# A change to a kernel

A Trainium2 kernel in raw Bass. Each change is traced through the code before it is run; then its result is given, and at the end why.

## The inputs

From the reference program:

~~~python
D_MODEL = 1024
BATCH = 1
SEQ = 512
DEPTH = 2
N_MIXERS = 2
SB_HEADS = 16
SB_HEAD_DIM = D_MODEL // SB_HEADS
Q_BLOCK = 128
HG_EXPAND = 128
HG_HEADS = D_MODEL // HG_EXPAND
HG_KEY_DIM = HG_EXPAND
HG_VAL_DIM = D_MODEL // HG_HEADS
HG_CHUNK = 64
D_FF = 4 * D_MODEL
N_SB = (DEPTH + N_MIXERS - 1) // N_MIXERS
N_HG = DEPTH // N_MIXERS
EPS = 1e-6
CHUNK = 64
CONV_K = 4
GLA_HEADS = 4
GLA_DK = 64
GLA_DV = 128
GLA_QK = GLA_HEADS * GLA_DK
GLA_WIDTH = GLA_HEADS * GLA_DV
GLA_GATE_RANK = 16
GLA_GATE_TEMP = 16.0
DIFF_HEADS = 4
DIFF_DH = 64
DIFF_DV = 2 * DIFF_DH
DIFF_QK = DIFF_HEADS * 2 * DIFF_DH
DIFF_WIDTH = DIFF_HEADS * DIFF_DV
MIX_WIDTH = GLA_WIDTH + DIFF_WIDTH
GLA_CONV_WIDTH = 2 * GLA_QK + GLA_WIDTH
SPLIT_SIZES = (GLA_QK, GLA_QK, GLA_WIDTH, GLA_GATE_RANK, GLA_WIDTH,
               DIFF_QK, DIFF_QK, DIFF_WIDTH, DIFF_WIDTH)
IN_WIDTH = 2 * GLA_QK + 2 * GLA_WIDTH + GLA_GATE_RANK + 2 * DIFF_QK + 2 * DIFF_WIDTH
_drawn_inputs = setup_inputs
def setup_inputs(seed=0):
    out = dict(first_inputs(seed))
    for name, value in second_inputs(seed + 1).items():
        if name != "x":
            out[name + "_2"] = value
    return out
def setup_inputs(seed=0):
    import zlib
    import numpy as np
    out = dict(_drawn_inputs(seed))
    spreads = {}
    factors = {'norm_gains': 2.988,
     'sb_q_gain': 8.0,
     'sb_k_gain': 8.0,
     'hg_norm_gain': 8.0,
     'b_ada_2': 3.701,
     'norm_g_2': 8.0,
     'w_gk_2': 3.286,
     'b_gk_2': 8.0,
     'gla_norm_g_2': 8.0,
     'qn_g_2': 8.0,
     'kn_g_2': 8.0,
     'lam_q1_2': 8.0,
     'lam_k1_2': 8.0,
     'lam_q2_2': 6.952,
     'lam_k2_2': 8.0,
     'diff_norm_g_2': 8.0}
    for name, (base, spread) in spreads.items():
        noise = np.random.default_rng([zlib.crc32(name.encode()), seed]).standard_normal(out[name].shape)
        drawn = base * np.exp(spread * noise) if base else spread * noise
        out[name] = __import__('jax').numpy.asarray(drawn.astype(out[name].dtype))
    for name, factor in factors.items():
        out[name] = (out[name] * factor).astype(out[name].dtype)
    return out
~~~

## The kernel

This version passes the check below. Parts that the changes do not touch are left out, as marked.

~~~python
import math
from contextlib import ExitStack
import numpy as np
import concourse.bass as bass
from concourse import mybir
P = 128
SEQ = 512
D_MODEL = 1024
KT = D_MODEL // P
ST = SEQ // P
D_FF = 4 * D_MODEL
FH = D_FF // 2 // P
# ... lines 13 to 16 left out
DH = 64
# ... lines 18 to 22 left out
GLA_PAIRS = 2
GATE_RANK = 16
MOD_TILES = 3 * KT
# ... lines 26 to 30 left out
AX = mybir.AxisListType
# ... lines 32 to 42 left out
ADA = 3
# ... lines 44 to 52 left out
M_ONES, M_HEADS, M_ID, M_KEEP = range(4)
N_MATS = M_KEEP + ST
# ... lines 55 to 68 left out
VC, NVEC = vector_columns()
class At:
    def __init__(self, rep, j=None, body=0):
        if isinstance(j, int):
            rep, j = rep + j * body, None
        self.rep, self.j, self.body = rep, j, body
    def __add__(self, k):
        return At(self.rep + k, self.j, self.body)
    def of(self, mul, add=0):
        v = self.rep * mul + add
        return v if self.j is None else self.j * (self.body * mul) + v
    @property
    def v(self):
        return self.of(1)
    def map(self, mul, add=0):
        return At(self.rep * mul + add, self.j, self.body * mul)
def build_program(nc, stream, ada_w, x_in, vecs_in, mats_in, lvmask_in, wgk_in, y_out):
    with ExitStack() as ctx:
# ... lines 87 to 90 left out
        def sem(name):
            return ctx.enter_context(nc.semaphore(name))
# ... lines 93 to 96 left out
        w_hi = sb("w_hi", [P, 2, KT, P], F32R)
        w_lo = sb("w_lo", [P, 2, KT, P], F32R)
        a_hi0 = sb("a_hi0", [P, KT, SEQ], F32R)
        a_lo0 = sb("a_lo0", [P, KT, SEQ], F32R)
        vecs = sb("vecs", [P, NVEC], F32)
        mats = sb("mats", [P, N_MATS, P], F32)
        lvmask = sb("lvmask", [P, NL, P], I32)
        mod = sb("mod", [P, 2, MOD_TILES], F32)
        small = sb("small", [P, 32], F32)
        sml = sb("sml", [P, 64], F32)
        acc = sb("acc", [P, SEQ], F32)
        wgk = sb("wgk", [GATE_RANK, 2, 2 * P], F32)
        scr = sb("scr", [P, 17, SEQ], F32)
# ... lines 110 to 116 left out
        ps_g = [psum(f"ps_g{i}", [P, SEQ]) for i in range(2)]
        ps_zt = ctx.enter_context(nc.psum_tensor("ps_zt", [P, 4, SEQ], F32))
        ps_z, ps_t = [ps_zt[:, i] for i in range(3)], ps_zt[:, 3]
        ps_o = psum("ps_o", [P, SEQ])
        ps_s = psum("ps_s", [P, SEQ])
        vecs_in_sem, mats_in_sem, late_in = sem("vecs_in_sem"), sem("mats_in_sem"), sem("late_in")
        x_in_sem = [sem(f"x_in{k}") for k in range(KT)]
        raw_in = [sem(f"raw_in{i}") for i in range(RAW)]
        whi_ready = sem("whi_ready")
        wlo_ready = sem("wlo_ready")
        tile_used = sem("tile_used")
        x_ready = sem("x_ready")
        xsq_ready = sem("xsq_ready")
        acc_ready = sem("acc_ready")
        acc_zero = sem("acc_zero")
        nstat_ready = sem("nstat_ready")
        nln_done = sem("nln_done")
        nrstd_ready = sem("nrstd_ready")
        h_tmp = sem("h_tmp")
        scaled = sem("scaled")
# ... lines 137 to 142 stand in the diff
        def ev(name):
            if name not in s:
                s[name] = sem(name)
            return s[name]
        def vec(name, k=0):
            return vecs[:, VC[name] + k:VC[name] + k + 1]
# ... lines 149 to 158 left out
        def split_hi(act, t):
            act.wait_ge(raw_in[raw_slot(t)], raw_count(t))
            if t.rep >= 2:
                act.wait_ge(tile_used, t.of(1, -1))
            nc.scalar.activation(w_hi[:, t.rep % 2], raw[:, raw_slot(t)], ACT.Copy).then_inc(whi_ready, 1)
        def split_lo(pool, t):
            pool.wait_ge(whi_ready, t.of(1, 1))
            pool.wait_ge(wlo_ready, t.v)
            for i in range(0, KT, 2):
                ks = slice(i, i + 2)
                ins = nc.gpsimd.tensor_tensor(w_lo[:, t.rep % 2, ks], raw[:, raw_slot(t), ks],
                                              w_hi[:, t.rep % 2, ks].bitcast(F32), ALU.subtract)
            ins.then_inc(wlo_ready, 1)
        def split_lo_dve(dve, t):
            dve.wait_ge(whi_ready, t.of(1, 1))
            dve.wait_ge(wlo_ready, t.v)
            nc.vector.tensor_tensor(w_lo[:, t.rep % 2], raw[:, raw_slot(t)], w_hi[:, t.rep % 2].bitcast(F32),
                                    ALU.subtract).then_inc(wlo_ready, 1)
        def gemm(pe, t, o, rhs, kts, first, last, waits=None, free=None):
            pe.wait_ge(whi_ready, t.of(1, 1))
            if free:
                pe.wait_ge(*free)
            bank = ps_g[o % 2]
            for n, (k, kk) in enumerate(kts):
                if waits is not None:
                    waits(pe, k, 0)
                nc.tensor.matmul(bank[:], w_hi[:, t.rep % 2, kk], rhs(k)[0], start=(first and n == 0), stop=False)
            for k, kk in kts:
                if waits is not None:
                    waits(pe, k, 1)
                nc.tensor.matmul(bank[:], w_hi[:, t.rep % 2, kk], rhs(k)[1], start=False, stop=False)
            pe.wait_ge(wlo_ready, t.of(1, 1))
            for n, (k, kk) in enumerate(kts):
                ins = nc.tensor.matmul(bank[:], w_lo[:, t.rep % 2, kk], rhs(k)[0], start=False,
                                       stop=(last and n == len(kts) - 1))
            if kts[-1][1] == KT - 1:
                ins.then_inc(tile_used, 1)
# ... lines 196 to 199 left out
        ALL = [(k, k) for k in range(KT)]
        H1, H2 = ALL[:KT // 2], ALL[KT // 2:]
        def absolute(dst, src):
            return nc.vector.tensor_scalar(dst.bitcast(I32), src.bitcast(I32), 0x7FFFFFFF, None, ALU.bitwise_and)
        def h_buf(n):
            return (a_hi0, a_lo0) if n in (5, 6) else (h_hi, h_lo)
        def early_hi(act, n, k, gain):
            act.activation(h_buf(n)[0][:, k], x[:, k], ACT.Copy, scale=gain(k)).then_inc(hhi_ready, 1)
        def early_lo(dve, n, k, gain):
            dve.wait_ge(hhi_ready, KT * n + k + 1)
            hi, lo = h_buf(n)
            nc.vector.scalar_tensor_tensor(lo[:, k], x[:, k], gain(k), hi[:, k].bitcast(F32), ALU.mult,
                                           ALU.subtract).then_inc(h_ready, 1)
        def rstd_act(act, n, power=-0.5):
            act.wait_ge(nstat_ready, n + 1)
            act.activation(rstd_x, ps_s[:], ACT.Ln, bias=small[:, 0:1], scale=1.0 / D_MODEL).then_inc(nln_done, 1)
            act.wait_ge(nln_done, n + 1)
            act.activation(rstd_x, rstd_x, ACT.Exp, scale=power).then_inc(nrstd_ready, 1)
        def clear_acc(dve, n):
            dve.wait_ge(nstat_ready, n + 1)
            nc.vector.memset(acc[:], 0.0).then_inc(acc_zero, 1)
            dve.wait_ge(acc_zero, n + 2)
        rstd_x = scr[:, 16]
        tmp_x = [scr[:, 14], scr[:, 15]]
        def norm_pe(pe, n):
# ... lines 225 to 228 left out
            nc.tensor.matmul(ps_s[:], mats[:, M_ONES], acc[:], start=True, stop=True).then_inc(nstat_ready, 1)
        def norm_lo(dve, l, k):
            n = 5 + 2 * l
            hi, lo = h_buf(n)
            dve.wait_ge(hhi_ready, KT * n + k + 1)
            nc.vector.scalar_tensor_tensor(lo[:, k], tmp_x[k % 2], mod[:, l, k:k + 1], hi[:, k].bitcast(F32), ALU.add,
                                           ALU.subtract).then_inc(h_ready, 1)
        def norm_tmp(dve, l, k):
            dve.wait_ge(h_ready, KT * (5 + 2 * l) + max(k - 1, 0))
            nc.vector.scalar_tensor_tensor(tmp_x[k % 2], x[:, k], mod[:, l, KT + k:KT + k + 1], rstd_x, ALU.mult,
                                           ALU.mult).then_inc(h_tmp, 1)
        def norm_hi(act, l, k):
            act.wait_ge(h_tmp, KT * l + k + 1)
            act.activation(h_buf(5 + 2 * l)[0][:, k], tmp_x[k % 2], ACT.Identity,
                           bias=mod[:, l, k:k + 1]).then_inc(hhi_ready, 1)
        def h_waits(n):
            return lambda pe, k, term: pe.wait_ge(h_ready if term else hhi_ready, KT * n + k + 1)
        xsq = [scr[:, 12], scr[:, 13]]
        def resid_dve(dve, t, d, r, q, gate=None, squares=True, down=False, nxt=None):
            dve.wait_ge(tile_used, t.of(1, 1))
            xd, bank = x[:, d.v], ps_g[(d if down else t).rep % 2][:]
            if down:
                dve.wait_ge(x_ready, r.v)
                nc.vector.tensor_tensor(tmp_x[0], bank, rstd_x, ALU.mult).then_inc(scaled, 1)
                dve.wait_ge(scaled, r.of(1, 1 - (KT if r.rep < 3 * KT else 2 * KT)))
                nc.vector.tensor_tensor(xd, tmp_x[0], xd, ALU.add).then_inc(x_ready, 1)
            elif gate is None:
                nc.vector.tensor_tensor(xd, bank, xd, ALU.add).then_inc(x_ready, 1)
# ... lines 257 to 306 left out
        class Turn:
# ... lines 308 to 311 left out
            def pe(self, pe, n, src, ready=None, free=None):
# ... lines 313 to 317 left out
                for i in range(ST):
                    ins = nc.tensor.transpose(self.bank[:, i * P:(i + 1) * P], src[:, i * P:(i + 1) * P],
# ... lines 320 to 333 left out
            def act(self, act, n):
                act.wait_ge(self.abs_ready, n.of(1, 1))
                act.activation(self.buf, self.buf, ACT.Exp, scale=-1.0).then_inc(self.exp_done, 1)
                act.wait_ge(self.exp_done, n.of(1, 1))
                act.activation(self.buf, self.buf, ACT.Ln, bias=1.0).then_inc(self.ln_ready, 1)
# ... lines 339 to 347 left out
        Z_SIDE = [0, 1, 1, 0]
# ... lines 349 to 352 left out
        qk_ready, z_ready, abs_ready, e_done, l_ready = (ev("qk_ready"), ev("z_ready"), ev("abs_ready"),
# ... lines 354 to 357 left out
        def unit(a, j, add=0):
            return a.of(ST, Z_ORDER.index(j) + add)
        def att_z(pe, a, j):
# ... lines 361 to 366 left out
            for h in range(2):
                rows = slice(DH * h, DH * h + DH)
                ins = nc.tensor.matmul(z_bank[Z_SIDE[j]][:, h, 0:w], qn[a.rep % 2][rows, P * j:P * j + P],
                                       kn[a.rep % 2][rows, 0:w], start=True, stop=True)
            ins.then_inc(z_ready, 1)
        def att_wt(pe, a, j):
            pe.wait_ge(wexp_ready, unit(a, j, 1))
            for h in range(2):
                for i in range(j + 1):
                    ins = nc.tensor.transpose(z_bank[Z_SIDE[j]][:, h, P * i:P * i + P], e_b[j][:, h, P * i:P * i + P],
                                              mats[:, M_ID])
            ins.then_inc(wt_turned, 1)
        def att_pv(pe, b):
# ... lines 380 to 382 left out
            for i in range(ST):
                for h in range(2):
                    ins = nc.tensor.matmul(ps_o[DH * h:DH * h + DH, P * i:SEQ],
# ... lines 386 to 450 left out
        def att_act(act, g, a, b):
# ... lines 452 to 462 left out
            if g:
                if g.rep == 0:
                    rstd_act(act, 0)
                    act.wait_ge(lam_dot, 1)
                    act.activation(sml[:, 56:60], ps_t[:, 0:4], ACT.Exp).then_inc(csil_act, 1)
# ... lines 468 to 485 left out
        def att_unit_dve(dve, a, j):
# ... lines 487 to 489 left out
            nc.vector.scalar_tensor_tensor(e[:, :, 0:w], z, 0.0, e[:, :, 0:w], ALU.max,
                                           ALU.add).then_inc(sp_ready, 1)
            dve.wait_ge(sp_ready, unit(a, j, 1))
            keep = mats[:, M_KEEP:M_KEEP + ST].rearrange("p i t -> p (i t)")[:, SEQ - w:SEQ]
            for h in range(2):
                back = e[:, h, 0:w][:, ::-1]
                nc.vector.tensor_tensor_scan(back, keep[:, ::-1], back, FAR, ALU.mult, ALU.add).then_inc(sum_ready, 1)
# ... lines 497 to 507 left out
        def att_u_dve(dve, g, i, dst):
            t = g.map(3, i)
            dve.wait_ge(tile_used, t.of(1, 1))
# ... lines 511 to 515 left out
            ins = nc.vector.tensor_tensor(dst, ps_g[t.rep % 2][:], rstd_x, ALU.mult)
            ins.then_inc(au_ready, 1)
# ... lines 518 to 563 left out
        def out_act(act, T, R, Q, squares=True, last=False, nxt=None):
# ... lines 565 to 570 left out
        def out_pool(pool, T, last=False):
            for d in range(KT - 2 if last else KT - 1):
                split_lo(pool, At(T + d + 2))
        def out_dve(dve, T, R, Q, gate=None, squares=True, nxt=None, low=False):
            def step(t, d, r, q):
                resid_dve(dve, t, d, r, q, gate, squares, False, nxt)
                if low and d.rep < KT - 1:
                    split_lo_dve(dve, t + 2)
            out_steps(dve, step, T, R, Q)
        r_b = [scr[:, 8], scr[:, 9]]
        s_b = [scr[:, 10], scr[:, 11]]
# ... lines 582 to 589 stand in the diff
            t0 = T + (quarter // 2) * (FH + 2 * KT) + (quarter % 2) * KT
            return At(t0 + k, j, 4), At((4 * m + quarter) * KT + k, j, 4)
        def before(u):
            return u.of(1, -1 if u.rep >= 2 else 0)
        def quarter_loop(eng, m, quarter):
            if quarter == 0:
                yield from range(KT // 4)
            else:
                with eng.Fori(0, KT // 4) as j:
                    yield j
        def ada_tile(m, quarter, j, k):
            place = quarter * (MOD_TILES // 4) + k
            return At(m * MOD_TILES + place, j, ADA), At(place, j, ADA)
# ... lines 603 to 622 stand in the diff
                if half:
                    pe.wait_ge(x_ready, R + KT)
                for quarter in (2 * half, 2 * half + 1):
                    for j in quarter_loop(pe, m, quarter):
                        for k in range(4):
                            t, u = ffn_tile(m, T, quarter, j, k)
                            if quarter == 0 and j == 0 and k == 0:
                                pe.wait_ge(x_ready, R - 1)
                                gemm(pe, t, k, h_rhs, H1, True, False, h_waits(n), (relu_done, before(u)))
                                norm_pe(pe, n)
# ... lines 633 to 640 stand in the diff
                        t, d, r, q = ffn_down_tile(T, R, Q, half, j, k)
                        pe.wait_ge(a_ready, U + KT)
                        gemm(pe, t, k, a_rhs, ALL, True, False, None, (x_ready, r.of(1, -1)))
# ... lines 644 to 649 stand in the diff
                    for j in quarter_loop(act, m, quarter):
                        for k in range(4):
                            t, u = ffn_tile(m, T, quarter, j, k)
                            if k < ADA:
                                i, _ = ada_tile(m, quarter, j, k)
                                if k == 0:
                                    act.wait_ge(ada_part, i.v)
# ... lines 657 to 661 left out
                            act.wait_ge(tile_used, t.of(1, 1))
                            act.wait_ge(asq_ready, before(u))
                            act.wait_ge(ahi_ready, before(u))
                            act.activation(r_b[k % 2], ps_g[k % 2][:], ACT.Relu).then_inc(relu_done, 1)
# ... lines 666 to 681 left out
        def ffn_pool(pool, m, T, n, R, Q):
            for half in range(2):
                for quarter in (2 * half, 2 * half + 1):
                    for j in quarter_loop(pool, m, quarter):
                        for k in range(4):
                            split_lo(pool, ffn_tile(m, T, quarter, j, k)[0] + 1)
                with pool.Fori(0, KT // 2) as j:
                    for k in range(4):
                        split_lo(pool, ffn_down_tile(T, R, Q, half, j, 0)[0] + (k + 1))
# ... lines 691 to 696 stand in the diff
                    for j in quarter_loop(dve, m, quarter):
                        for k in range(4):
# ... lines 699 to 705 stand in the diff
                                                    ALU.mult).then_inc(asq_ready, 1)
                            dve.wait_ge(asq_ready, u.of(1, 1))
                            dve.wait_ge(ahi_ready, u.of(1, 1))
                            nc.vector.tensor_tensor(lo[:, at], s_b[k % 2], hi[:, at].bitcast(F32),
                                                    ALU.subtract).then_inc(a_ready, 1)
                with dve.Fori(0, KT // 2) as j:
# ... lines 712 to 719 stand in the diff
            nc.vector.scalar_tensor_tensor(mod[:, m, KT:2 * KT], mod[:, m, KT:2 * KT], 1.0, g, ALU.add,
                                           ALU.mult).then_inc(mod_ready, 1)
            dve.wait_ge(mod_ready, 2 * m + 2)
        kk, bb, hv, qq, sg = ([scr[:, 2 * i + k] for k in range(2)] for i in range(5))
        ls_b, lf_b, u1_b, hsq_b, hrstd_b, u0_b = (scr[:, 10 + i] for i in range(6))
        u_b, kf_b, ot_b = [u0_b, u1_b], u0_b, hsq_b
# ... lines 726 to 745 left out
        def hg_level_pe(pe, a, n):
# ... lines 747 to 761 left out
            for i in range(ST):
# ... lines 763 to 767 left out
                ins = nc.tensor.matmul(out, k[:, ts], rhs, start=True, stop=True)
            ins.then_inc(hlev_ready, 1)
# ... lines 770 to 783 left out
        def hg_pv_pe(pe, a):
# ... lines 785 to 788 left out
            for i in range(ST):
                for j in range(i, ST):
                    s = sd_b[:, P * i:P * i + P] if i == j else si_b[:, P * INTER[i, j]:P * INTER[i, j] + P]
                    ins = nc.tensor.matmul(ps_o[:, P * j:P * j + P], hv[a.rep % 2][:, P * i:P * i + P], s,
                                           start=(i == j == 0), stop=(i == j == ST - 1), skip_group_check=True)
            ins.then_inc(hpv_ready, 1)
        OUT_A, OUT_B = ALL[:4], ALL[4:KT - 2]
        def hg_pe(pe, g, a, b):
            t = g.map(4, T_HG) if g else None
            waits = h_waits(2) if g and g.rep == 0 else None
# ... lines 799 to 801 left out
            if g: gemm(pe, t, 0, h_rhs, H1, True, False, waits, (hu_ready, g.of(4, -1)) if g.rep else None)
# ... lines 803 to 805 left out
            if g: gemm(pe, t, 0, h_rhs, H2, False, True, waits)
            if a: hg_level_pe(pe, a, 0)
            if a: hg_level_pe(pe, a, 1)
            if drain: gemm(pe, *o[0], a_rhs, OUT_A, True, False, None, (hu_ready, 4 * HG_HEADS - 1))
            if b: h_unit.pe_stat(pe, b)
            if b and not a:
                for d in range(2):
                    gemm(pe, *o[d], a_rhs, ALL[KT - 2:KT - 1], False, False, lambda e, k, term: e.wait_ge(holo_ready, k + 1))
# ... lines 814 to 816 left out
            if drain: gemm(pe, *o[0], a_rhs, OUT_B, False, False)
            if a: hg_level_pe(pe, a, 3)
            if g: gemm(pe, t + 2, 0, h_rhs, H1, True, False, None, (hu_ready, g.of(4, 1)))
            if drain: gemm(pe, *o[1], a_rhs, OUT_A, True, False, None, (hu_ready, 4 * HG_HEADS))
# ... lines 821 to 899 left out
        def hg_front_dve(dve, g, part, stage=0):
            t, par = g.map(4, T_HG), g.rep % 2
            n = g.map(3, max(part - 1, 0))
            bank = u_b[part % 2]
# ... lines 904 to 974 left out
        def hg_sel_dve(dve, a, n):
# ... lines 976 to 987 left out
            nc.vector.copy_predicated(dst, mask.unsqueeze(1).to_broadcast(shape), src).then_inc(hsel_done, 1)
# ... lines 989 to 1056 left out
        ITEMS = [("gla", p) for p in range(GLA_PAIRS)] + [("diff", h) for h in range(DIFF_HEADS)]
        FIRST_TILE = {it: 3 + 4 * it[1] if it[0] == "gla" else 1 + 6 * GLA_PAIRS + 4 * it[1] for it in ITEMS}
        R_TILE = 2
        OWN = {"gla": {}, "diff": {1: [("evac", 0)], 2: [("stat", "q")], 3: [("evac", 1)], 4: [("stat", "k")],
                                   5: [("evac", 2)], 6: [("turn", "v")], 7: [("evac", 3)],
                                   8: [("ln", 3), ("evac2", 3), ("exp", 3)], 9: [("evac3", 3)]}}
        for _c in range(4):
            OWN["gla"].setdefault(2 * _c + 1, []).extend([("taps", _c), ("evac", _c)])
            OWN["gla"].setdefault(2 * _c + 2, []).append(("ln", _c))
            OWN["gla"].setdefault(2 * _c + 3, []).append(("evac2", _c))
            OWN["gla"][2 * _c + 4] = [("exp", _c), ("evac3", _c)]
        for _i in (1, 3, 5, 7, 9):
# ... lines 1069 to 1077 stand in the diff
            OWN["gla"].setdefault(2 * _c + (3 if _c == 4 else 2), []).insert(0 if _c == 4 else 3, ("evac3", _c))
        BACK = {("gla", "gla"): {0: [("decay",)], 1: [("decay2",)], 2: [("turn", 0)], 4: [("turn", 1)],
                                 6: [("turn", "k")], 8: [("update",)], 10: [("read",), ("square", 0)],
                                 11: [("stat", 0), ("square", 1)], 12: [("olo", 0)], 13: [("stat", 1)],
                                 14: [("olo", 1)]},
                ("gla", "diff"): {0: [("decay",)], 1: [("decay2",), ("turn", 0)], 2: [("turn", 1)],
                                  3: [("turn", "k")], 4: [("update",)], 6: [("read",), ("square", 0)],
# ... lines 1085 to 1091 left out
        def schedule():
# ... lines 1093 to 1095 left out
            for it in ITEMS + [None]:
                first = it == ITEMS[0]
                n = 0 if it is None else (8 if first else 12 if it[0] == "gla" else 8)
                due = [list(left.get(i, [])) for i in range(20)]
                if it:
                    own = OWN["gla0" if first else it[0]]
# ... lines 1102 to 1109 stand in the diff
                        due[i] += [s + (before,) for s in back[i]]
                for half in range(n):
                    if not first or half >= 2:
                        steps.append(("gemm", FIRST_TILE[it] + half // 2, half % 2))
                    steps += due[half]
                left = {i - n: due[i] for i in range(n, 20) if due[i]}
# ... lines 1116 to 1123 left out
        STEPS = schedule()
        STATS = [s[1:] for s in STEPS if s[0] == "stat"]
        TURNS = [s[1:] for s in STEPS if s[0] == "turn"]
        SWISH = [s[1:] for s in STEPS if s[0] == "evac3"]
        SILUS = [s[1:] for s in STEPS if s[1:] in SWISH and s[0] == "evac"]
        def nth(order, key, l):
            return At(l * len(order) + order.index(key))
        def swish_n(c, it, l):
            return l * len(SWISH) + SWISH.index((c, it)) + 1
        def item_n(it, l, per=1):
# ... lines 1134 to 1137 left out
        cv_b, bls_b, gx_b, glr_b = [scr[:, 12], scr[:, 13]], scr[:, 14], scr[:, 15], scr[:, 16]
# ... lines 1139 to 1144 left out
        b_ls, b_turn = LogSig("b_ls", bls_b), Turn("b_turn", ps_t)
# ... lines 1146 to 1153 left out
        bstd_used, bexp_ready, bres_ready, cv_done, dv_ready = (ev("bstd_used"), ev("bexp_ready"), ev("bres_ready"),
                                                                ev("cv_done"), ev("dv_ready"))
        glr_ready, gate_ready, gx_ready, gb_ready = ev("glr_ready"), ev("gate_ready"), ev("gx_ready"), ev("gb_ready")
# ... lines 1157 to 1160 left out
        drec_ready, dscale_ready, dp_ready, dattn_ready, dturned, dat_ready, dpv_ready = (
            ev("drec_ready"), ev("dscale_ready"), ev("dp_ready"), ev("dattn_ready"), ev("dturned"), ev("dat_ready"),
            ev("dpv_ready"))
        bog_ready, bohi_ready, bolo_ready = ev("bog_ready"), ev("bohi_ready"), ev("bolo_ready")
        N_BACK = 2 * GLA_PAIRS + DIFF_HEADS
        def out_n(it, m, l):
            return l * N_BACK + (2 * it[1] + m if it[0] == "gla" else 2 * GLA_PAIRS + it[1])
        def reader(tile, l):
            if tile < R_TILE:
                return z_out, 2 * l + tile + 1
            if tile < FIRST_TILE["diff", 0]:
                p = int(tile >= FIRST_TILE["gla", 1])
                c = tile - FIRST_TILE["gla", p]
                if c < 4:
                    return cv_done, (l * GLA_PAIRS + p) * 12 + 3 * c + 3
                return bres_ready, swish_n(c, ("gla", p), l)
            h, c = divmod(tile - FIRST_TILE["diff", 0], 4)
            if c < 2:
                return bstd_used, nth(STATS, ("qk"[c], ("diff", h)), l).v + 1
            if c == 2:
                return dv_ready, item_n(("diff", h), l) + 1
            return bres_ready, swish_n(c, ("diff", h), l)
# ... lines 1183 to 1193 left out
        def b2_rhs(n):
            hi, lo = h_buf(n)
            return lambda k: (hi[:, k], lo[:, k])
        def shift_pe(pe, l, i):
            t = At(T_B2 + l * B2_TILES + i)
            pe.wait_ge(whi_ready, t.of(1, 1))
            for k in range(KT):
                ins = nc.tensor.matmul(ps_o[:, i:i + 1], raw[:, raw_slot(t), k], mod[:, l, k:k + 1], start=(k == 0),
                                       stop=(k == KT - 1))
            ins.then_inc(ws_done, 1)
        def start_pe(pe, l):
            T, n = T_B2 + l * B2_TILES, 5 + 2 * l
            first = b2_rhs(n - 1)
            shift_pe(pe, l, 0)
            gemm(pe, At(T), T, first, H1, True, False, h_waits(n - 1), (x_ready, (6 + l) * KT - 1))
            norm_pe(pe, 4 + l)
# ... lines 1210 to 1219 stand in the diff
                it = s[-1]
                if s[0] == "start":
                    start_pe(pe, l)
                elif s[0] == "gemm":
                    tile, half = s[1], s[2]
                    gemm(pe, At(T + tile), T + tile, b2_rhs(5 + 2 * l), H2 if half else H1, not half, bool(half), None,
                         None if half else reader(tile - 2, l))
                elif s[0] == "gate":
                    p = s[1]
                    pe.wait_ge(glr_ready, l + 1)
# ... lines 1230 to 1232 left out
                elif s[0] == "out":
                    d, k0, k1 = s[1:]
                    tile = B2_TILES - KT + d
                    gemm(pe, At(T + tile), T + tile, b2_rhs(4 + 2 * l), ALL[k0:k1], k0 == 0, False,
                         lambda e, k, term: e.wait_ge(bolo_ready, l * N_BACK + k + 1), reader(tile - 2, l) if k0 == 0 else None)
# ... lines 1238 to 1244 left out
                elif s[0] == "turn":
# ... lines 1246 to 1255 left out
                    for i in range(ST):
                        ts = slice(P * i, P * i + P)
                        ins = nc.tensor.transpose(ps_t[:, ts], src[:, ts], mats[:, M_ID])
                    ins.then_inc(b_turn.turned, 1)
                elif s[0] == "update":
                    pe.wait_ge(b_turn.done, nth(TURNS, ("k", it), l).v + 1)
                    for c in range(NCH):
                        r = slice(CHUNK * (c % 2), CHUNK * (c % 2) + CHUNK)
                        for m in range(2):
                            ins = nc.tensor.matmul(
# ... lines 1266 to 1269 left out
                    ins.then_inc(gu_ready, 1)
                elif s[0] == "read":
# ... lines 1272 to 1276 left out
                    for c in range(NCH):
                        cs = slice(CHUNK * c, CHUNK * c + CHUNK)
                        for m in range(2):
                            r = slice(DH * m, DH * m + DH)
                            ins = nc.tensor.matmul((ps_o if m == 0 else ps_z[2])[:, cs], st_b[r, P * c:P * c + P],
                                                   res[parity(it)][0][r, cs], start=True, stop=True)
                            if c == NCH - 1:
                                ins.then_inc(go_ready, 1)
                elif s[0] == "scores":
                    j, w = s[1], P * (s[1] + 1)
                    pe.wait_ge(bstd_used, nth(STATS, ("k", it), l).v + 1)
# ... lines 1288 to 1292 left out
                elif s[0] == "attn":
# ... lines 1294 to 1296 left out
                    for i in range(j + 1):
                        ts = slice(P * i, P * i + P)
                        ins = nc.tensor.transpose(ps_z[2][:, ts], p_b[j % 2][0][:, ts], mats[:, M_ID])
                    ins.then_inc(dturned, 1)
                elif s[0] == "pv":
                    pe.wait_ge(dat_ready, (item_n(it, l) + 1) * ST)
                    pe.wait_ge(bog_ready, out_n(it, 0, l))
                    for i in range(ST):
                        ins = nc.tensor.matmul(ps_o[:, P * i:SEQ], res[parity(it)][2][:, P * i:P * i + P],
                                               at_b[:, i, P * i:SEQ], start=(i == 0), stop=(i == ST - 1))
                    ins.then_inc(dpv_ready, 1)
        def b2_act(act, l):
            T = T_B2 + l * B2_TILES
            for s in STEPS:
# ... lines 1311 to 1325 left out
                elif s[0] == "gate_in":
                    act.wait_ge(tile_used, T + R_TILE + 1)
                    act.activation(glr_b[0:GATE_RANK], ps_g[(T + R_TILE) % 2][0:GATE_RANK], ACT.Copy).then_inc(glr_ready, 1)
                elif s[0] == "zlog":
# ... lines 1330 to 1332 left out
                    act.activation(g_ls.buf, u, ACT.Abs, bias=ws).then_inc(g_ls.abs_ready, 1)
                    act.wait_ge(g_ls.abs_ready, n.v + 1)
                    act.activation(u, u, ACT.Identity, bias=ws)
                    g_ls.act(act, n)
                elif s[0] == "zexp":
                    act.wait_ge(g_ls.ready, log_of(("zlog",) + s[1:], l).v + 1)
# ... lines 1339 to 1348 left out
                elif s[0] == "taps":
                    c = s[1]
                    act.wait_ge(tile_used, T + FIRST_TILE[it] + c + 1)
                    if c >= 2:
                        act.wait_ge(bres_ready, swish_n(c - 2, it, l))
                    elif it[1]:
# ... lines 1355 to 1360 stand in the diff
                    act.wait_ge(b_ls.ready, nth(SILUS, s[1:], l).v + 1)
                    dst = res[parity(it)][s[1]]
                    act.activation(dst, dst, ACT.Exp).then_inc(bexp_ready, 1)
                elif s[0] == "evac" and it[0] == "diff" and s[1] < 3:
                    tile = FIRST_TILE[it] + s[1]
                    act.wait_ge(tile_used, T + tile + 1)
                    bank = ps_g[(T + tile) % 2][:]
                    if s[1] < 2:
                        b_unit.act_square(act, nth(STATS, ("qk"[s[1]], it), l), bank)
                    else:
# ... lines 1371 to 1373 left out
                        act.activation(bvT_b, bank, ACT.Copy).then_inc(dv_ready, 1)
# ... lines 1375 to 1383 left out
                elif s[0] == "stat":
# ... lines 1385 to 1387 left out
                    if s[1] not in ("q", "k"):
                        k = out_n(it, s[1] if it[0] == "gla" else 0, l)
                        act.wait_ge(bog_ready, k + 1)
                        act.activation(h_buf(4 + 2 * l)[0][:, k % N_BACK], bot_b, ACT.Copy).then_inc(bohi_ready, 1)
# ... lines 1392 to 1408 left out
        def b2_silu_dve(dve, l, c, it, src):
            dve.wait_ge(bexp_ready, swish_n(c, it, l))
            dst = res[parity(it)][c]
            scale = float(DH) ** -0.5 if it[0] == "gla" and c == 0 else 1.0
            nc.vector.scalar_tensor_tensor(dst, dst, scale, src, ALU.mult, ALU.mult).then_inc(bres_ready, 1)
        def b2_dve(dve, l):
            T = T_B2 + l * B2_TILES
            for s in STEPS:
# ... lines 1417 to 1425 stand in the diff
                        if k in (3, 6):
                            i = k // 4
                            dve.wait_ge(tile_used, T + i + 1)
                            nc.vector.tensor_tensor(z_b[i], ps_g[(T + i) % 2][:], rstd_x, ALU.mult).then_inc(z_out, 1)
                    norm_lo(dve, l, KT - 2)
                    norm_lo(dve, l, KT - 1)
                    dve.wait_ge(acc_zero, 6 + l)
# ... lines 1433 to 1438 left out
                elif s[0] == "gate2":
                    p, n = s[1], log_of(("gate", s[1]), l)
                    g_ls.dve_min(dve, n, gx_b, gx_b)
                    dve.wait_ge(g_ls.ready, n.v + 1)
                    for c in range(NCH):
                        cs = slice(CHUNK * c, CHUNK * c + CHUNK)
                        nc.vector.tensor_tensor_scan(gb_b[p][:, cs], mats[:, M_ONES, 0:CHUNK], gx_b[:, cs], 0.0,
                                                     ALU.mult, ALU.add).then_inc(gb_ready, 1)
                elif s[0] == "taps":
                    c, bank = s[1], ps_g[(T + FIRST_TILE[it] + s[1]) % 2]
                    src = silu_src(c, it, l)
                    dve.wait_ge(cv_first, (l * GLA_PAIRS + it[1]) * 4 + c + 1)
                    done = (l * GLA_PAIRS + it[1]) * 12 + 3 * c
                    for tap in range(1, 4):
                        if tap > 1:
                            dve.wait_ge(cv_done, done + tap - 1)
# ... lines 1455 to 1465 stand in the diff
                elif s[0] == "evac3":
                    b2_silu_dve(dve, l, s[1], it, silu_src(s[1], it, l))
                elif s[0] == "stat":
                    n = nth(STATS, s[1:], l).v
                    src = stat_src(s[1], it, l)[0]
                    dve.wait_ge(b_unit.rstd_ready, n + 1)
# ... lines 1472 to 1485 left out
                elif s[0] == "olo":
                    k = out_n(it, s[1] if it[0] == "gla" else 0, l)
                    dve.wait_ge(bohi_ready, k + 1)
                    hi, lo = h_buf(4 + 2 * l)
# ... lines 1490 to 1499 left out
                elif s[0] == "update":
# ... lines 1501 to 1504 left out
                    for c in range(NCH):
# ... lines 1506 to 1508 left out
                        else:
                            dve.wait_ge(gs_ready, n * NCH + c)
                            nc.vector.scalar_tensor_tensor(st_b[:, P * c:P * c + P], st_b[:, P * (c - 1):P * c],
                                                           sml[:, c:c + 1], u, ALU.mult, ALU.add).then_inc(gs_ready, 1)
                elif s[0] == "scores":
                    j, w = s[1], P * (s[1] + 1)
                    for m in range(2):
# ... lines 1516 to 1520 left out
                        nc.vector.reduce_max(sml[:, 16 + k:17 + k], ps_z[m][:, 0:w], AX.X).then_inc(dmax_ready, 1)
# ... lines 1522 to 1535 left out
                    nc.vector.scalar_tensor_tensor(p0, p1, sml[:, 41 + 2 * j:42 + 2 * j], p0, ALU.mult,
                                                   ALU.add).then_inc(dattn_ready, 1)
# ... lines 1538 to 1571 left out
        def _(sp):
            def weights_in(k):
                sp.dma_start(raw[:, k], stream[k].rearrange("p (k f) -> p k f", f=P)).then_inc(raw_in[k], 16)
            sp.dma_start(vecs[:], vecs_in).then_inc(vecs_in_sem, 16)
            weights_in(0)
            for k in range(KT):
                sp.dma_start(x[:, k], x_in[k]).then_inc(x_in_sem[k], 16)
            sp.dma_start(mats[:], mats_in.rearrange("p (m f) -> p m f", f=P)).then_inc(mats_in_sem, 16)
            weights_in(1)
            weights_in(2)
            sp.dma_start(lvmask[:], lvmask_in.rearrange("p (m f) -> p m f", f=P)).then_inc(late_in, 16)
            sp.dma_start(wgk[:], wgk_in).then_inc(late_in, 16)
            def load(t):
                sp.wait_ge(wlo_ready, t.of(1, 2 - RAW))
                sp.dma_start(raw[:, raw_slot(t)], stream[t.v].rearrange("p (k f) -> p k f", f=P)
                             ).then_inc(raw_in[raw_slot(t)], 16)
# ... lines 1588 to 1593 stand in the diff
            for t in range(T_ATT_O + (T_END - T_ATT_O) // RAW * RAW, T_END):
                load(At(t))
            for k in range(KT):
                sp.wait_ge(x_ready, UPDATES - KT + k + 1)
                sp.dma_start(y_out[k], x[:, k]).then_inc(y_done, 16)
            sp.wait_ge(y_done, 16 * KT)
        @block.tensor
        def _(pe):
# ... lines 1602 to 1613 left out
        def _(act):
# ... lines 1615 to 1635 left out
        def _(dve):
            nc.vector.memset(acc[:], 0.0).then_inc(acc_zero, 1)
# ... lines 1638 to 1649 left out
            nc.vector.scalar_tensor_tensor(small[:, 24:32], c, 0.0, small[:, 16:24], ALU.min,
                                           ALU.subtract).then_inc(csil_dve, 1)
            dve.wait_ge(acc_zero, 1)
# ... lines 1653 to 1658 left out
            nc.vector.tensor_tensor(csil, c, small[:, 16:24], ALU.mult).then_inc(csil_dve, 1)
            dve.wait_ge(csil_act, 4)
            for l in range(2):
                nc.vector.tensor_scalar(sml[:, 60:61], sml[:, 56 + 2 * l:57 + 2 * l], LAM_INIT[l], None,
                                        ALU.add).then_inc(lam_ready, 1)
# ... lines 1664 to 1683 left out
        def _(pool):
# ... lines 1685 to 1693 left out
def lay_out(np, a):
    def tiles(w, cols):
        picked = [w[:, c:c + P].reshape(KT, P, P).transpose(1, 0, 2).reshape(P, KT * P) for c in cols]
        return np.stack(picked)
    def ffn(w1, w2):
        out = []
        for half in range(2):
# ... lines 1701 to 1705 left out
    full = [P * d for d in range(KT)]
    stream = [tiles(a["sb_w_qkv"][0], [D_MODEL * m + P * p for p in range(PAIRS) for m in range(3)]),
              tiles(a["sb_w_o"][0], full), ffn(a["mlp_w1"][0], a["mlp_w2"][0]),
              tiles(a["hg_w_in"][0], [D_MODEL * m + P * h for h in range(HG_HEADS) for m in (1, 2, 0, 3)]),
              tiles(a["hg_w_o"][0], full), ffn(a["mlp_w1"][1], a["mlp_w2"][1])]
    for l in range(2):
# ... lines 1712 to 1718 stand in the diff
        return np.concatenate([v, v]).reshape(P, 1)
    vecs = [col(a["norm_gains"][0, 0]), col(a["norm_gains"][0, 1]), col(a["norm_gains"][1, 0]),
            col(a["norm_gains"][1, 1]), twice(a["sb_q_gain"][0]), twice(a["sb_k_gain"][0]), col(a["hg_norm_gain"][0]),
            col(a["c_2"][0])]
    for l in range(2):
        lam = np.stack([a[f"lam_{n}_2"][l] for n in ("q1", "k1", "q2", "k2")], 1)
# ... lines 1725 to 1728 left out
    vecs = np.concatenate(vecs, 1)
    r, c = np.arange(P)[:, None], np.arange(P)[None, :]
    keep = [P * i + c != SEQ - P - 1 + r for i in range(ST)]
    mats = np.stack([r == r + 0 * c, r // DH == c // DH, r == c] + keep,
# ... lines 1733 to 1754 left out
~~~

## The check

Each version is built for the chip and then run in the instruction-level simulator with its race detector on. The run must end, and the outputs must be finite and agree with the reference within bounds. A version can fail by a data race, a semaphore race, a deadlock, NaN or inf, wrong values, a read of memory that it has not written, or a refusal by the build. The simulator fills memory that was never written with NaN and refuses most reads of bytes that still belong to an earlier tile. The race detector takes semaphore waits and drains, with what follows from them, as order. Queue order serves between TensorE's matmuls and transposes, except in the row-tile case below; on another engine it does not order a compute instruction's write after an earlier compute instruction's read, whatever the distance. It also counts as data races, when nothing orders them, two engines on one PSUM bank and 32-partition quadrant, reads included; two matmuls from different row tiles of one tiling mode into one bank and quadrant; and two Pool instructions in which different Q7 cores both read or both write the same 16 partitions, the cores being counted from each operand's start partition. A wait on an engine's compute instruction covers its earlier compute instructions. Most reads of SBUF or PSUM bytes last written under another tensor's name are refused, padding included.

## Change 1, to the kernel above

~~~diff
--- before.py
+++ after.py
@@ -137,6 +137,7 @@
         hhi_ready = sem("hhi_ready")
         h_ready = sem("h_ready")
         matr_ready = sem("matr_ready")
+        csil_out, csil_dram = sem("csil_out"), nc.dram_tensor("csil_dram", (1, D_MODEL), F32, kind="Internal").ap()
         y_done = sem("y_done")
         csil_act, csil_dve, lam_dot, lam_ready = sem("csil_act"), sem("csil_dve"), sem("lam_dot"), sem("lam_ready")
         s = {}
@@ -582,8 +583,7 @@
         relu_done, asq_ready, ahi_ready, a_ready = ev("relu_done"), ev("asq_ready"), ev("ahi_ready"), ev("a_ready")
         ada_in = [sem(f"ada_in{i}") for i in range(ADA)]
         ada_mul, ada_part = ev("ada_mul"), ev("ada_part")
-        ada_sum = scr[:, 6, 0:ADA * P].rearrange("p (k f) -> p k f", f=P)
-        ada_used, mod_ready = ev("ada_used"), ev("mod_ready")
+        csil_row, csil_in, mod_ready = scr[:, 6:8].rearrange("p a (k f) -> p (a k) f", f=P), ev("csil_in"), ev("mod_ready")
         ada_b = [scr[:, 2 * i:2 * i + 2].rearrange("p a (k f) -> p (a k) f", f=P) for i in range(ADA)]
         csil = small[:, 8:16]
         def ffn_tile(m, T, quarter, j, k):
@@ -603,20 +603,13 @@
         def ffn_down_tile(T, R, Q, half, j, k):
             return (At(T + half * (FH + 2 * KT) + FH + 2 * k, j, 4), At(k, j, 2), At(R + half * KT + k, j, 2),
                     At(Q + k, j, 2))
-        def modulation_dve(dve, i):
+        def modulation_dve(dve, m, i, col):
             slot = i.rep % ADA
             dve.wait_ge(ada_in[slot], (i.rep // ADA + 1) * 16 if i.j is None else i.j * 16 + (i.rep // ADA * 16 + 16))
-            nc.vector.tensor_tensor(ada_b[slot], ada_b[slot], csil.unsqueeze(2).to_broadcast([P, KT, P]),
-                                    ALU.mult).then_inc(ada_mul, 1)
+            nc.vector.tensor_tensor(ada_b[slot], ada_b[slot], csil_row, ALU.mult).then_inc(ada_mul, 1)
             dve.wait_ge(ada_mul, i.of(1, 1))
-            if i.rep >= ADA:
-                dve.wait_ge(ada_used, i.of(1, 1 - ADA))
-            nc.vector.tensor_reduce(ada_sum[:, slot], ada_b[slot].rearrange("p k f -> p f k"), AX.X,
-                                    ALU.add).then_inc(ada_part, 1)
-        def modulation_pe(pe, i, col):
-            pe.wait_ge(ada_part, i.of(1, 1))
-            nc.tensor.matmul(ps_t[:, bass.ds(col.v, 1)], ada_sum[:, i.rep % ADA], mats[:, M_ONES, 0:1], start=True,
-                             stop=True).then_inc(ada_used, 1)
+            col = mod[:, m, col.v:col.v + 1] if col.j is None else mod[:, m, bass.ds(col.v, 1)]
+            nc.vector.tensor_reduce(col, ada_b[slot].rearrange("p k f -> p (k f)"), AX.X, ALU.add).then_inc(ada_part, 1)
         def ffn_pe(pe, m, T, n, R, Q):
             for half in range(2):
                 U = (2 * m + half) * FH
@@ -633,8 +626,6 @@
                                 gemm(pe, t, k, h_rhs, H2, False, True, h_waits(n))
                             else:
                                 gemm(pe, t, k, h_rhs, ALL, True, True, None, (relu_done, before(u)))
-                            if k:
-                                modulation_pe(pe, *ada_tile(m, quarter, j, k - 1))
                 pe.wait_ge(relu_done, U + FH)
                 with pe.Fori(0, KT // 2) as j:
                     for k in range(2):
@@ -644,6 +635,9 @@
                         pe.wait_ge(a_ready, U + FH)
                         gemm(pe, t + 1, k, a_rhs, [(KT + i, i) for i in range(KT)], False, True)
         def ffn_act(act, m, T, n, R, Q, nxt=None):
+            act.wait_ge(csil_out, 16)
+            act.dma_start(csil_row, csil_dram.to_broadcast([P, D_MODEL]).rearrange("p (k f) -> p k f", f=P)
+                          ).then_inc(csil_in, 16)
             for half in range(2):
                 for quarter in (2 * half, 2 * half + 1):
                     dst = a_hi0 if quarter % 2 == 0 else a_hi1
@@ -691,6 +685,7 @@
         def ffn_dve(dve, m, T, n, R, Q, nxt=None):
             dve.wait_ge(nrstd_ready, n + 1)
             clear_acc(dve, n)
+            dve.wait_ge(csil_in, 16 * (m + 1))
             for half in range(2):
                 for quarter in (2 * half, 2 * half + 1):
                     hi, lo = (a_hi0, a_lo0) if quarter % 2 == 0 else (a_hi1, a_lo1)
@@ -699,7 +694,7 @@
                             t, u = ffn_tile(m, T, quarter, j, k)
                             at = At(k, j, 4).v
                             if k < ADA:
-                                modulation_dve(dve, ada_tile(m, quarter, j, k)[0])
+                                modulation_dve(dve, m, *ada_tile(m, quarter, j, k))
                             dve.wait_ge(relu_done, u.of(1, 1))
                             dve.wait_ge(a_ready, before(u))
                             nc.vector.tensor_tensor(s_b[k % 2], r_b[k % 2], r_b[k % 2],
@@ -712,8 +707,8 @@
                     for k in range(2):
                         t, d, r, q = ffn_down_tile(T, R, Q, half, j, k)
                         resid_dve(dve, t + 1, d, r, q, None, half == 1, True, nxt if half else None)
-            dve.wait_ge(ada_used, MOD_TILES * (m + 1))
-            nc.vector.tensor_tensor(mod[:, m], ps_t[:, 0:MOD_TILES], vecs[:, VC[f"b_ada{m}"]:VC[f"b_ada{m}"] + MOD_TILES],
+            dve.wait_ge(ada_part, MOD_TILES * (m + 1))
+            nc.vector.tensor_tensor(mod[:, m], mod[:, m], vecs[:, VC[f"b_ada{m}"]:VC[f"b_ada{m}"] + MOD_TILES],
                                     ALU.add).then_inc(mod_ready, 1)
             dve.wait_ge(mod_ready, 2 * m + 1)
             g = vecs[:, VC[f"norm_g{m}"]:VC[f"norm_g{m}"] + KT]
@@ -1069,9 +1064,9 @@
             OWN["gla"][_i].sort(key=lambda s: ("taps", "evac2", "evac").index(s[0]))
         OWN["gla0"] = {i: list(OWN["gla"][i]) for i in OWN["gla"]}
         for _i, _z in ((5, 0), (9, 1)):
-            for _k, _s in enumerate([("zlog", _z), ("zmin", _z), ("zexp", _z)]):
-                OWN["gla0"].setdefault(_i + _k, []).append(_s)
-            OWN["gla0"].setdefault(_i + 2, []).append(("evac3", 4 + _z))
+            OWN["gla0"].setdefault(_i, []).append(("zlog", _z))
+            OWN["gla0"].setdefault(_i + 2, []).append(("zmin", _z))
+            OWN["gla0"].setdefault(_i + 4, []).extend([("zexp", _z), ("evac3", 4 + _z)])
         for _c in range(4, 6):
             OWN["gla"].setdefault(2 * _c + 1, []).append(("evac", _c))
             OWN["gla"].setdefault(2 * _c + 2, []).extend([("ln", _c), ("evac2", _c), ("exp", _c)])
@@ -1102,8 +1097,8 @@
                     for i in own:
                         due[i] += [s + (it,) for s in own[i]]
                     if it[0] == "gla":
-                        due[0].append(("gate", it[1]))
-                        due[2 if first else 1].insert(0, ("gate2", it[1]))
+                        due[3].append(("gate", it[1]))
+                        due[5].append(("gate2", it[1]))
                 if before:
                     back = BACK[before[0], it[0] if it else "diff"]
                     for i in back:
@@ -1210,10 +1205,23 @@
             gemm(pe, At(T), T, first, H2, False, True, h_waits(n - 1))
             shift_pe(pe, l, 1)
             gemm(pe, At(T + 1), T + 1, first, ALL, True, True, None, (x_ready, (6 + l) * KT))
+            hi, lo = h_buf(n)
             for half in (H1, H2):
                 for i in (2, 3):
-                    gemm(pe, At(T + i), T + i, b2_rhs(n), half, half is H1, half is H2, h_waits(n),
-                         reader(i - 2, l) if half is H1 else None)
+                    t, slot, bank = At(T + i), (T + i) % 2, ps_g[(T + i) % 2]
+                    pe.wait_ge(whi_ready, t.of(1, 1))
+                    pe.wait_ge(*reader(i - 2, l))
+                    for k, _ in half:
+                        pe.wait_ge(hhi_ready, KT * n + k + 1)
+                        nc.tensor.matmul(bank[:], w_hi[:, slot, k], hi[:, k], start=(k == 0), stop=False)
+                    for k, _ in half:
+                        pe.wait_ge(h_ready, KT * n + k + 1)
+                        nc.tensor.matmul(bank[:], w_hi[:, slot, k], lo[:, k], start=False, stop=False)
+                    if half is H2:
+                        pe.wait_ge(wlo_ready, t.of(1, 1))
+                        for k in range(KT):
+                            ins = nc.tensor.matmul(bank[:], w_lo[:, slot, k], hi[:, k], start=False, stop=(k == KT - 1))
+                        ins.then_inc(tile_used, 1)
         def b2_pe(pe, l):
             T = T_B2 + l * B2_TILES
             for s in STEPS:
@@ -1355,6 +1363,12 @@
                         act.wait_ge(bres_ready, swish_n(c + 2, ITEMS[0], l))
                     act.activation(cv_b[c % 2], ps_g[(T + FIRST_TILE[it] + c) % 2][:], ACT.Copy,
                                    scale=vec(f"conv{l}", 3 * KT + conv_tile(c, it))).then_inc(cv_first, 1)
+                elif s[0] == "ln" and it[0] == "gla" and s[1] < 4:
+                    c, n = s[1], nth(SILUS, s[1:], l)
+                    act.wait_ge(cv_done, (l * GLA_PAIRS + it[1]) * 12 + 3 * c + 3)
+                    act.wait_ge(b_ls.ready, n.v)
+                    act.activation(b_ls.buf, cv_b[c % 2], ACT.Abs).then_inc(b_ls.abs_ready, 1)
+                    b_ls.act(act, n)
                 elif s[0] == "ln":
                     b_ls.act(act, nth(SILUS, s[1:], l))
                 elif s[0] == "exp":
@@ -1417,9 +1431,10 @@
                 it = s[-1]
                 if s[0] == "start":
                     dve.wait_ge(nrstd_ready, 5 + l)
-                    nc.vector.memset(acc[:], 0.0).then_inc(acc_zero, 1)
                     dve.wait_ge(tile_used, T)
                     for k in range(KT):
+                        if k == 2:
+                            nc.vector.memset(acc[:], 0.0).then_inc(acc_zero, 1)
                         if k >= 2:
                             norm_lo(dve, l, k - 2)
                         norm_tmp(dve, l, k)
@@ -1455,11 +1470,9 @@
                         nc.vector.scalar_tensor_tensor(src[:, tap:SEQ], bank[:, 0:SEQ - tap],
                                                        vec(f"conv{l}", (3 - tap) * KT + conv_tile(c, it)),
                                                        src[:, tap:SEQ], ALU.mult, ALU.add).then_inc(cv_done, 1)
-                elif s[0] == "evac" and (it[0] == "gla" or s[1] == 3):
+                elif s[0] == "evac" and (s[1] > 3 if it[0] == "gla" else s[1] == 3):
                     c = s[1]
                     dve.wait_ge(tile_used, T + FIRST_TILE[it] + c + 1)
-                    if it[0] == "gla" and c < 4:
-                        dve.wait_ge(cv_done, (l * GLA_PAIRS + it[1]) * 12 + 3 * c + 3)
                     b_ls.dve_abs(dve, nth(SILUS, (c, it), l), silu_src(c, it, l))
                 elif s[0] == "evac2":
                     b_ls.dve_min(dve, nth(SILUS, s[1:], l), silu_src(s[1], it, l), res[parity(it)][s[1]])
@@ -1588,6 +1601,8 @@
             with sp.Fori(0, PAIRS - 1) as j:
                 for k in range(RAW - 1):
                     load(At(RAW - 1 + k, j, RAW - 1))
+            sp.wait_ge(csil_dve, 2)
+            sp.dma_start(csil_dram.rearrange("o (p k) -> p (o k)", p=P), csil).then_inc(csil_out, 16)
             with sp.Fori(0, (T_END - T_ATT_O) // RAW) as j:
                 for k in range(RAW):
                     load(At(T_ATT_O + k, j, RAW))
@@ -1712,7 +1727,8 @@
         stream.append(tiles(a["w_in_2"][l], B2_COLUMNS))
         stream.append(tiles(a["w_out_2"][l], full))
     stream = np.concatenate(stream)
-    ada = np.concatenate([tiles(a["w_ada_2"][l], [P * i for i in range(MOD_TILES)]) for l in range(2)])
+    ada = np.concatenate([a["w_ada_2"][l].T.reshape(MOD_TILES, P, KT, P).transpose(0, 1, 3, 2).reshape(MOD_TILES, P, D_MODEL)
+                          for l in range(2)])
     def col(v):
         return v.reshape(-1, P).T
     def twice(v):
~~~

### Trace

1. The diff in order:
   - Semaphore `csil_out` and DRAM row `csil_dram` are added.
   - `ada_sum` (scr 6) and `ada_used` go. `csil_row` (scr 6:8) and `csil_in` arrive.
   - `modulation_dve` multiplies by `csil_row` and reduces straight into a `mod` column. `modulation_pe` and its `ps_t` matmuls go.
   - `ffn_act` issues a broadcast DMA, and `ffn_dve` waits `csil_in`.
   - The final `mod` add runs in place behind `ada_part`.
   - The schedule moves zmin/zexp, `evac3` 4 and 5, `gate` and `gate2`.
   - `start_pe` moves the `w_lo` terms into the second half.
   - For gla c<4, Abs moves from DVE `evac` to ACT `ln`.
   - The acc memset moves to k==2.
   - SP writes `csil_dram`, and the host layout of `ada` changes.

2. Is the layout consistent? `csil[p,k]` holds c[128k+p]. SP writes it through "o (p k) -> p (o k)", so DRAM element 8p+k is c[128k+p]. The host takes `w_ada.T` as (24, 128 cols, 8, 128) and transposes to (24, 128, p, k), so position 8p+k holds row 128k+p. The two agree. The product summed over 1024 gives one output column per partition, which is what the old ones-matmul left in `ps_t[:, col]`. The bias layout is untouched.

3. Shapes. `scr[:, 6:8]` is 2×512 = 1024 fp32, viewed [128, 8, 128], the same as `ada_b`. `ada_b` takes 0..5, `r_b` 8,9, `s_b` 10,11, `xsq` 12,13, `tmp_x` 14,15 and `rstd_x` 16, so 6 and 7 are free in the FFN. The reduce takes [128,1024] to [128,1], as `reduce_max` into one `sml` column does. `bass.ds(col.v, 1)` serves loop quarters, and `col.j is None` serves quarter 0.

4. Is `csil` finished when SP reads it? SP waits `csil_dve` 2, and the printed increments are the min-subtract and then the product. Lines 1638 to 1649 are left out and could hold an earlier increment. Even then, SP has just passed `load`'s waits on `wlo_ready` through the attention loop. Those follow Pool, then ACT's `whi_ready`, then `tile_used`, then PE, whose bank reuse needs DVE's later `au_ready`. DVE computed `csil` before that loop, so the order holds without relying on the 2.

5. The broadcast DMA: ACT waits `csil_out` 16, the full increment the Trainium skill's DMA page requires for landed data. Could scr 6:8 still be in use? ACT has passed `split_hi` waits on `tile_used` for the output projection. PE reached those after attention (m=0) or HG (m=1), behind the DVE and Pool work feeding it. For m=1 the m=0 reads by DVE are far behind. DVE waits `csil_in` 16 and then 32; the DMAs are separated by that whole chain, so no increment can stand in for another.

6. Ada buffers. The multiply is in place, then `ada_mul` i+1 is waited, then the reduce increments `ada_part`. ACT waits `ada_part` i.v at k==0 (0, 3, 6 ... 24 for m=1), which covers reads of the slots. At the end DVE waits 24 or 48, reads all columns and writes in place at equal indices. Old `ada_used` also ordered the `ps_t` read; that read is gone with it. No use of the name `ada_used` remains in the printed lines.

7. `start_pe`: the order is H1 on tiles 2 and 3, then H2 on both. First product `start=(k == 0)`, last `stop=(k == KT - 1)` in the `w_lo` loop. Each tile has one bank, (T+2)%2 or (T+3)%2, so neither start clears the other's bits. All eight `w_lo` products appear once, `tile_used` once per tile. `hhi_ready` and `h_ready` are waited for every k before the `w_lo` loop reads `hi`. `gate_in` overwrites part of scr 16 (`rstd_x`) after `tile_used` T+3; PE's tile-3 H1 had by then waited `z_out` 2l+2, so DVE's reads are over.

8. The memset: the previous PE reader of `acc` is covered by `nrstd_ready` 5+l, waited before k=0. It moves behind the `tile_used` T wait and two `norm_tmp`s, and `acc_zero` 6+l is still waited after the loop.

9. ACT `ln`, c<4: waits `cv_done` 3c+3, then `b_ls.ready` n, writes scr 14 and increments `abs_ready`. At c=0, l=0, `ready` 0 passes at once. Does an old `tmp_x[0]` read in scr 14 remain? `cv_done` is a later DVE instruction than the last `norm_lo`. Is `cv_b` overwritten under the Abs? `taps` c+2 waits `bres_ready` of c, which follows exp, min and ln of c. DVE's `evac2` gets its conv order through `ln_ready` after ACT's own wait.

10. Can mixed increments of `abs_ready` meet one wait? DVE's abs for c=4 in gla1 sits at 9 after `evac2` 3, which waits `ln_ready` of n-1, itself after abs n-1. ACT's abs waits `ready` n. The increments alternate in a strict chain. `SILUS` still finds the `evac` steps.

11. Schedule, gla0 (n=8). At 3: `gate`. At 5: taps 2, evac2 1, evac 2, zlog 0, then gate2. ACT's zlog 0 comes after gate in the log order. Before gate2, DVE first needs ACT's taps 2 and ln 1, both earlier on ACT, so no cycle appears. At 7 zmin 0; at 9 (gla1's 1) evac2 3, zexp 0, evac3 4, zlog 1; at gla1's 3 zmin 1 precedes gate 1; at 5 zexp 1 and evac3 5 precede gla1's taps 2 and gate2. ACT exps and DVE `evac3`s stay in one order: c2, c4, c3 of gla0, then gla1 c0, then gla0 c5. `swish_n` is computed from the steps, so counts follow.

12. Consumers: gla0's `decay` is at gla1's 0, after gate2 at 5 of 8; gla1's gate2 at 5 of 12 precedes its decay. gla0's stat 0 at 11 and stat 1 at 13 follow evac3 5 at 5. Where `z_b`, `gb_b` and the gate's PSUM bank live is left out (1139 to 1144, 1146 to 1153, 1230 to 1232), so their longer lives cannot be fully checked. `gate_in` and the gate's waits are partly unseen as well.

13. Weighing: no printed line shows a fault. The riskiest new access is the DMA into scr 6:8; the `tile_used` waits on ACT's path close it against earlier users, and `csil_in` against its readers. The residual doubt is the shifted gate and z schedule over unseen buffers. The forecast is a pass.

Verdict before the run: it passes the check (chance of passing: 76 in 100).

### Result

The version failed with a data race.

~~~text
PsumBankConflict: PSUM bank conflict (core 0): PE WRITE(ps_g0) and the earlier Activation READ(ps_g0) both use PSUM bank 0, partitions 0-31, and nothing orders them: the earlier instruction is Activation instruction #975 and engine PE is only synchronized with Activation instructions through #974.
Prior Instruction I-10584 : ACT Activation wait:S[tile_used]>=203 out=[dt.float32@scr_set+8192:[[8704, 16], [1, 512]]] in=[dt.float32@ps_g0_set:[[512, 16], [1, 512]], 0, 1, 0] func=ActivationFunctionType.Copy  update:S[glr_ready]++1
Current Instruction I-5034 :  PE Matmult wait:S[cv_done]>=0 out=[dt.float32@ps_g0_set:[[512, 128], [1, 512]]] in=[dt.float32r@a_hi0_set:[[4096, 128], [1, 512]], dt.float32r@w_hi_set:[[2048, 128], [1, 128]]] start_tensor_calc=True stop_tensor_calc=False tile_size=(128, 128) tile_position=(0, 0) 
~~~

## Trying a fix

The message sets ACT's `gate_in` copy out of `ps_g0` (it waits `tile_used` 203 and raises `glr_ready`) against a PE matmul that starts that bank behind `cv_done>=0`. Tile 4 shares the bank of `R_TILE` 2, so its first half waits `reader(2, l)`. Tile 2 misses the `z_out` branch and gives p = 0, c = -1, hence `cv_done` at l * 24 + 0: nothing for l = 0, only the previous layer for l = 1. Formerly `gate` in `due[0]` waited `glr_ready` l + 1 before that product. The line `due[3].append(("gate", it[1]))` puts it after tile 4's first half. The bank's reuse has to wait for the copy. Naming `glr_ready` in `reader` covers both layers and keeps the new schedule; the other tiles name true readers.

~~~diff
--- before.py
+++ after.py
@@ -1164,4 +1164,6 @@
             if tile < R_TILE:
                 return z_out, 2 * l + tile + 1
+            if tile == R_TILE:
+                return glr_ready, l + 1
             if tile < FIRST_TILE["diff", 0]:
                 p = int(tile >= FIRST_TILE["gla", 1])
~~~

`glr_ready` is raised by the copy itself, once per layer, so l + 1 orders tile 4's start after the read of the bank. The copy needs only `tile_used` T + 3, which PE raises in `start_pe`, and PE formerly waited the same count before tile 4, so a deadlock is unlikely. No space is added. The remaining risk is a second fault in the moved gate and z steps, whose banks and waits stand partly in left-out lines. Chance of passing: 77 in 100.

The patched version passed the check.

The pass confirms that the missing order was the copy's: the pair no longer races, and the moved steps show no further fault in the simulator, though the patched version was not run on a chip. The patch cures the fault. Its wait orders the copy before its bank's next start, as the original schedule did, so no part of the change is given up. The change's other hunks were not tested singly.

## Why change 1 failed

The race detector counts two engines on one PSUM bank and quadrant, reads included; the passing kernel was kept clean by the gate step's wait, not by `reader`. The Trainium skill's PSUM page says a TensorE write and a ScalarE read there at once raise `PSUM_COLLISION`, with wrong read data. So on a chip the copy could read wrong data; it was not run there.

The trace in hindsight. No step evaluated `reader` for the gate tile. Step 11 walked the new places of `gate` and `gate2` and asked only about cycles, counts and the order of the log, exp and `evac3` steps. It never asked which PE instructions the wait on `glr_ready` had been ordering.

Step 7 came nearest: "`gate_in` overwrites part of scr 16" checks the copy's SBUF output, but not its source, `ps_g[(T + R_TILE) % 2]`. Its reason for that output is also wrong: `norm_tmp` for k = 7 reads `rstd_x` after the second `z_out`, and what covers that read is ACT's own wait on `h_tmp` in `norm_hi` for k = 7, which ACT passes before `gate_in`.

Step 12 put its doubt on unseen lines, yet the copy, the guard and the wait are all printed. So step 13's "no printed line shows a fault" was false. Computing that one call, with the loop that emits each gemm before `due[half]`, would have shown it. The patched version passed with the change's hunks otherwise as they were.

To carry over. When a schedule change moves a step that contains a semaphore wait, list the later instructions on that engine which the wait had been guarding. Then evaluate the explicit guard of each one that now runs before the moved wait, at its actual index: a threshold of 0 orders nothing.
